# A change to a kernel

A Trainium2 kernel in raw Bass for eight cores. Each change is traced through the code before it is run; then its result is given, and at the end why.

## The inputs

From the reference program:

~~~python
D_MODEL = 2048
BATCH = 16
SEQ = 256
DEPTH = 1
DEC_BATCH = 8
DEC_SEQ = 1024
PAST_LEN = 512
GRID_W = 64
N_HEADS = 16
N_KV_HEADS = 4
HEAD_DIM = 128
ROPE_THETA = 10000.0
Q_BLOCK = 128
N_RET_HEADS = 8
RET_KEY_DIM = 128
RET_VAL_DIM = 256
RET_CHUNK = 128
D_FF = ((8 * D_MODEL // 3 + 255) // 256) * 256
EPS = 1e-6
ATTN_Q = N_HEADS * HEAD_DIM
ATTN_KV = N_KV_HEADS * HEAD_DIM
RET_QK = N_RET_HEADS * RET_KEY_DIM
RET_V = N_RET_HEADS * RET_VAL_DIM
IN_SPLITS = (ATTN_Q, ATTN_KV, ATTN_KV, RET_QK, RET_QK, RET_V, RET_V, D_MODEL, D_MODEL)
IN_OFFSETS = tuple(sum(IN_SPLITS[:i + 1]) for i in range(len(IN_SPLITS) - 1))
N_IN = sum(IN_SPLITS)
kernel_name = 'hybrid_gqa_retention_prefix_dit_step'
def setup_inputs(seed: int = 0) -> dict:
    key = jax.random.key(seed)
    ks = jax.random.split(key, 32)
    f32 = jnp.float32
    def nrm(k, shape, scale):
        return jax.random.normal(k, shape, f32) * scale
    base_decay = jnp.log(2.0 ** (5.0 + jnp.arange(N_RET_HEADS, dtype=f32)) - 1.0)
    return {
        'x_prompt': nrm(ks[0], (BATCH, SEQ, D_MODEL), 1.0),
        'x_sample': nrm(ks[1], (DEC_BATCH, DEC_SEQ, D_MODEL), 1.0),
        'cache_attn_k': nrm(ks[2], (DEC_BATCH, DEPTH, PAST_LEN, N_KV_HEADS, HEAD_DIM), 1.0),
        'cache_attn_v': nrm(ks[3], (DEC_BATCH, DEPTH, PAST_LEN, N_KV_HEADS, HEAD_DIM), 1.0),
        'state_ret_fwd': nrm(ks[4], (DEC_BATCH, DEPTH, N_RET_HEADS, RET_KEY_DIM, RET_VAL_DIM), 0.5),
        'state_ret_bwd': nrm(ks[5], (DEC_BATCH, DEPTH, N_RET_HEADS, RET_KEY_DIM, RET_VAL_DIM), 0.5),
        'c': nrm(ks[6], (DEC_BATCH, D_MODEL), 1.0),
        'c_ctx': nrm(ks[7], (D_MODEL,), 1.0),
        'norm_attn': 1.0 + nrm(ks[8], (DEPTH, D_MODEL), 0.01),
        'norm_ffn': 1.0 + nrm(ks[9], (DEPTH, D_MODEL), 0.01),
        'w_mod': nrm(ks[10], (DEPTH, D_MODEL, 6 * D_MODEL), 0.5 * D_MODEL ** -0.5),
        'b_mod': nrm(ks[11], (DEPTH, 6 * D_MODEL), 0.01),
        'w_in': nrm(ks[12], (DEPTH, D_MODEL, N_IN), D_MODEL ** -0.5),
        'q_norm': 1.0 + nrm(ks[13], (DEPTH, HEAD_DIM), 0.01),
        'k_norm': 1.0 + nrm(ks[14], (DEPTH, HEAD_DIM), 0.01),
        'ret_decay_fwd': base_decay[None, :] + nrm(ks[15], (DEPTH, N_RET_HEADS), 0.01),
        'ret_decay_bwd': base_decay[None, :] + nrm(ks[16], (DEPTH, N_RET_HEADS), 0.01),
        'ret_norm': 1.0 + nrm(ks[17], (DEPTH, RET_V), 0.01),
        'w_branch_attn': nrm(ks[18], (DEPTH, ATTN_Q, D_MODEL), ATTN_Q ** -0.5),
        'w_branch_ret': nrm(ks[19], (DEPTH, RET_V, D_MODEL), RET_V ** -0.5),
        'w_out': nrm(ks[20], (DEPTH, D_MODEL, D_MODEL), D_MODEL ** -0.5),
        'w_ffn_gate': nrm(ks[21], (DEPTH, D_MODEL, D_FF), D_MODEL ** -0.5),
        'w_ffn_up': nrm(ks[22], (DEPTH, D_MODEL, D_FF), D_MODEL ** -0.5),
        'w_ffn_down': nrm(ks[23], (DEPTH, D_FF, D_MODEL), D_FF ** -0.5),
        'final_norm': 1.0 + nrm(ks[24], (D_MODEL,), 0.01),
    }
~~~

## The kernel

This version passes the check below. Parts that the changes do not touch are left out, as marked.

~~~python
import math
import bisect
from contextlib import ExitStack
import numpy as np
import concourse.bass as bass
import concourse.mybir as mybir
# ... lines 7 to 12 stand in the diff
DFF = 5632
NIN = 13312
EPS = 1e-6
NTOK = 1536
NSLOT = 4
STOP = 99
SLOTE = 4096
# ... lines 20 to 26 stand in the diff
    t += [(0, 16, 5120 + 256 * i, 256) for i in range(32)]
    return t
def w_in_index(c0):
# ... lines 30 to 33 left out
    return 28 + (c0 - 5120) // 256
TILES = {
    "w_mod": [(0, 16, 256 * i, 256) for i in range(48)],
# ... lines 37 to 46 stand in the diff
    for (_, nk, _, nc_) in TILES[name]:
        offs.append(o)
        o += 128 * nk * nc_
    return offs, o
def pack_weight(name, W):
    W = np.asarray(W, dtype=np.float32)
    offs, total = tile_offsets(name)
    out = np.empty((total,), np.float32)
    for (r0, nk, c0, nc_), o in zip(TILES[name], offs):
        blk = W[r0:r0 + nk * 128, c0:c0 + nc_].reshape(nk, 128, nc_).transpose(1, 0, 2)
        out[o:o + 128 * nk * nc_] = blk.reshape(-1)
    return out
class Buf:
    __slots__ = ("name", "last_w", "readers", "excl", "by_eng")
    def __init__(self, name="", excl=False):
        self.name = name
        self.last_w = None
        self.readers = []
        self.excl = excl
        self.by_eng = {}
# ... lines 67 to 74 left out
        self.last = None
class Op:
    __slots__ = ("eng", "fn", "deps", "signal", "cnt", "dsem", "dval", "is_dma", "epoch", "idx", "cdep")
    def __init__(self, eng, fn, epoch, idx):
# ... lines 79 to 84 left out
        self.dsem = None
# ... lines 86 to 98 left out
class Kern:
    ENGS = ("pe", "act", "dve", "pool", "sp")
    def __init__(self, nc, stack):
# ... lines 102 to 104 left out
        self.sem = {e: stack.enter_context(nc.semaphore("s_" + e)) for e in self.ENGS}
# ... lines 106 to 118 left out
    def dsem(self, name, group=False, exempt=False):
        d = DSem(self.stack.enter_context(self.nc.semaphore("d_" + name)), name, group, exempt)
        self.dsems.append(d)
        return d
    def _adddep(self, op, d):
# ... lines 124 to 131 left out
        if d.is_dma:
            if op.is_dma and d.dsem is op.dsem and d.dsem.group:
# ... lines 134 to 177 left out
    def dma(self, queue, fn, dsem, reads=(), writes=(), is_out=False, bar=False):
# ... lines 179 to 181 left out
        o.dsem = dsem
        dsem.n += 1
        o.dval = 16 * dsem.n
        dsem.last = o
# ... lines 186 to 190 left out
    def flush(self):
# ... lines 192 to 198 left out
        for e in self.ENGS:
            h = self.h[e]
            known = self.known[e]
            for o in self.pending[e]:
                need = {}
                for d in o.deps:
                    if d.is_dma:
                        key, val = d.dsem.h, (16 * d.dsem.n if d.dsem.group else d.dval)
# ... lines 207 to 216 left out
                if o.is_dma:
                    ins.then_inc(o.dsem.h, 16)
# ... lines 219 to 221 left out
    def barrier(self):
        fin = {}
        for e in ("pe", "act", "dve", "pool"):
            o = self.lastop[e]
            if o is not None and not o.is_dma and o.epoch == self.epoch:
                o.signal = True
                fin[e] = o
        self.finals[self.epoch] = fin
        deps = list(fin.values())
        for d in self.dsems:
            if not d.exempt and d.last is not None:
                deps.append(d.last)
        self.flush()
        self.epoch += 1
        self.bar_deps = deps
        self.bar_pending = {"pe", "act", "dve", "sp"}
    def finish(self):
# ... lines 239 to 241 left out
        for o in self.out_dmas:
            if fin.get(o.dsem.h, 0) < o.dval:
                fin[o.dsem.h] = o.dval
        for key, val in fin.items():
            h.wait_ge(key, val)
def build():
    nc = bass.Bass("TRN2", target_bir_lowering=False)
    def din(name, shape):
        return nc.dram_tensor(name, list(shape), F32, kind="ExternalInput").ap()
    def dout(name, shape):
        return nc.dram_tensor(name, list(shape), F32, kind="ExternalOutput").ap()
    x_d = din("x", [NTOK, D])
# ... lines 254 to 258 left out
    ctab_d = din("ctab", [128, NCT])
# ... lines 260 to 264 left out
    def wt(nm, idx):
        (_, nk, _, nc_) = TILES[nm][idx]
        o = woffs[nm][idx]
# ... lines 268 to 273 stand in the diff
    nsf_d = dout("nsf", [2, 8, 128, 256])
    nsb_d = dout("nsb", [2, 8, 128, 256])
    with ExitStack() as st0:
        K = Kern(nc, st0)
        uniq = [0]
        def sbt(st, name, shape, dt):
            uniq[0] += 1
            return st.enter_context(nc.sbuf_tensor(f"sb_{name}_{uniq[0]}", list(shape), dt))
        def MM(out, lhsT, rhs, start, stop, reads, writes):
            K.op("pe", lambda: nc.tensor.matmul(out, lhsT=lhsT, rhs=rhs, start=start, stop=stop), reads, writes)
        def TRP(out, in_, ident, reads, writes):
            K.op("pe", lambda: nc.tensor.transpose(out, in_, ident), reads, writes)
        def ACT(out, in_, func, reads, writes, scale=1.0, bias=0.0, accum_out=None):
            if accum_out is None:
                K.op("act", lambda: nc.scalar.activation(out=out, in_=in_, func=func, bias=bias, scale=scale), reads, writes)
            else:
                K.op("act", lambda: nc.scalar.activation(out=out, in_=in_, func=func, bias=bias, scale=scale, accum_out=accum_out), reads, writes)
        def TS(out, in0, s1, s2, op0, op1, reads, writes):
            if s2 is None:
                K.op("dve", lambda: nc.vector.tensor_scalar(out=out, in0=in0, scalar1=s1, scalar2=None, op0=op0), reads, writes)
            else:
                K.op("dve", lambda: nc.vector.tensor_scalar(out=out, in0=in0, scalar1=s1, scalar2=s2, op0=op0, op1=op1), reads, writes)
        def TT(out, in0, in1, op, reads, writes):
            K.op("dve", lambda: nc.vector.tensor_tensor(out=out, in0=in0, in1=in1, op=op), reads, writes)
        def STT(out, in0, scalar, in1, op0, op1, reads, writes):
            K.op("dve", lambda: nc.vector.scalar_tensor_tensor(out=out, in0=in0, scalar=scalar, in1=in1, op0=op0, op1=op1), reads, writes)
        def CPV(out, in_, reads, writes):
            K.op("dve", lambda: nc.vector.tensor_copy(out=out, in_=in_), reads, writes)
        def CPA(out, in_, reads, writes):
            K.op("act", lambda: nc.scalar.copy(out=out, in_=in_), reads, writes)
# ... lines 304 to 310 stand in the diff
        sct = sbt(st0, "sct", [128, 16, 2], BF16)
# ... lines 312 to 324 stand in the diff
        cb = Buf("const")
        csem = K.dsem("const", group=True)
# ... lines 327 to 334 stand in the diff
        cvsem = K.dsem("cv")
        rot = {"mm": 0, "aux": 0, "tr": 0, "w": 0, "mm2": 0, "bo": 0}
        def bank(group):
            if group == "mm":
                i = rot["mm"] % 4
            elif group == "mm2":
                i = (0, 1, 5)[rot["mm2"] % 3]
            elif group == "bo":
                i = 2 + rot["bo"] % 2
            elif group == "aux":
                i = 4 + rot["aux"] % 2
            else:
                i = 6 + rot["tr"] % 2
            rot[group] += 1
            return pbk[i], pbb[i]
        def wload(parts):
            s = rot["w"] % NSLOT
            rot["w"] += 1
            for src, off in parts:
                ne = src.shape[1]
                DMA("pool", wsl[s][:, off:off + ne], src, wsem[s], [], [wbuf[s]])
            return wsl[s], wbuf[s]
        def wview(slot, off, nk, ncol):
            return slot[:, off:off + nk * ncol].rearrange("p (k n) -> p k n", k=nk)
# ... lines 359 to 365 stand in the diff
        if STOP <= -5:
            K.finish()
# ... lines 368 to 383 left out
        mb2 = Buf("mod2")
        modq = list(range(48 if STOP >= 0 else 0))
        def mod_step(n=1, bk_=None):
            for _ in range(n):
# ... lines 388 to 390 left out
                slot, wb = wload([(wt("w_mod", cblk), 0)])
                wv = wview(slot, 0, 16, 256)
# ... lines 393 to 402 left out
        def mod_flush():
            mod_step(len(modq))
            if not gsf_done[0]:
# ... lines 406 to 411 stand in the diff
                return
            k_ = min(n, 16 - (48 - len(modq)))
# ... lines 414 to 419 left out
        def col(t3, j, w):
            return t3[:, j, w:w + 1]
# ... lines 422 to 430 left out
        for seg in SEGS:
            if STOP < 1 or (STOP < 5 and seg["name"] == "P"):
                continue
            tok0, ntok, w, latent = seg["tok0"], seg["ntok"], seg["w"], seg["latent"]
# ... lines 435 to 441 stand in the diff
                with ExitStack() as st1:
                    xsl = [sbt(st1, f"xsl{i}", [128, D], F32) for i in range(2)]
                    xn = [sbt(st1, f"xn{i}", [128, D], BF16) for i in range(2)]
# ... lines 445 to 450 left out
                    def p1_A(t):
                        s = t % 2
                        DMA("sp", xsl[s][:], x_d[tok0 + t * 128: tok0 + (t + 1) * 128, :], xsem[s], [], [xb[s]])
# ... lines 454 to 485 left out
                K.barrier()
# ... lines 487 to 494 left out
                def acc_fm(bk, bkb, ncols, lhs_fn, rhs_fn, nk, reads_fn):
                    for k in range(nk):
                        MM(bk[:, 0:ncols], lhs_fn(k), rhs_fn(k), k == 0, k == nk - 1, reads_fn(k), [bkb])
                with ExitStack() as st2:
                  if STOP >= 2:
# ... lines 500 to 506 left out
                      t1_ = [sbt(st2, f"t1{i}", [128, 512], F32) for i in range(2)]
                      t2_ = [sbt(st2, f"t2{i}", [128, 512], F32) for i in range(2)]
                      nrm_i = [0]
# ... lines 510 to 515 stand in the diff
                          vout = sbt(st2, "vout", [128, 4, 512], F32)
                      kTb = [[Buf() for _ in range(12)] for _ in range(4)]
                      vb = [[Buf() for _ in range(2)] for _ in range(12)]
# ... lines 519 to 521 left out
                      rdb = [Buf(), Buf()]
                      pTb = [Buf() for _ in range(3)]
                      cksem = cvsem
                      def qk_norm_A(bk, bkb, normcol):
# ... lines 526 to 528 left out
                          sqt, rst, knt = sqt_[pi], rst_[pi], knt_[pi]
                          sqb, rsb, knb = sqb_[pi], rsb_[pi], knb_[pi]
# ... lines 531 to 536 left out
                      def qk_norm_B(pi, dst, dstbufs, tokc0, is_k_out=None):
                          n = 512
                          knt, t1, t2 = knt_[pi], t1_[pi], t2_[pi]
                          knb, t1b, t2b = knb_[pi], t1b_[pi], t2b_[pi]
# ... lines 541 to 548 stand in the diff
                              if is_k_out is not None:
                                  g = is_k_out
                                  tb_, tbb = bank("tr")
# ... lines 552 to 597 left out
                      if not latent:
                          DMA("sp", nk_d.rearrange("(t p) c -> p t c", p=128), kout[:], osem, [koutb], [], is_out=True)
# ... lines 600 to 611 left out
                      if not latent:
                          DMA("sp", nv_d.rearrange("(t p) c -> p t c", p=128), vout[:], osem, [voutb], [], is_out=True)
                      if latent:
                          DMA("pool", vall[:, 8:12, :], cv_d.rearrange("(c p) n -> p c n", p=128), cksem, [],
                              [vb[8 + c][jj] for c in range(4) for jj in range(2)], bar=True)
                          for c in range(4):
                              DMA("sp", cks[:], ck_d[c * 128:(c + 1) * 128, :], xsem[0], [], [ckb])
# ... lines 619 to 645 left out
                      def q_attn(g, j):
                          if True:
# ... lines 648 to 661 left out
                              for idx in range(len(steps)):
                                  hl, q0, qn, i, kc, nkc, un = steps[idx]
                                  if idx + 2 < len(steps):
                                      emit_st(idx + 2)
                                  ob, obb = obanks[un % 2]
# ... lines 667 to 671 left out
                                  MM(db[:, 0:qn], onesb[:], p_[:, 0:qn], i == 0, i == nkc - 1, [cb, pTb[idx % 3]], [dbb])
                                  if i == nkc - 1:
                                      head = 4 * g + hl
# ... lines 675 to 682 stand in the diff
                      q_proj_chain(*qtiles[0])
                      for qi_, (g, j) in enumerate(qtiles):
# ... lines 685 to 687 left out
                K.barrier()
                with ExitStack() as st3:
                  if STOP >= 3:
                      def two(name, shape, dt):
                          return [sbt(st3, f"{name}{i}", shape, dt) for i in range(2)]
# ... lines 693 to 705 left out
                      Sfb = sbt(st3, "Sfb", [128, 8, 256], BF16)
                      Sbb = sbt(st3, "Sbb", [128, 8, 256], BF16)
# ... lines 708 to 713 stand in the diff
                          if n is None:
                              return [Buf(), Buf()]
# ... lines 716 to 719 left out
                      sgb = [[[Buf() for _ in range(2)] for _ in range(2)] for _ in range(2)]
# ... lines 721 to 793 left out
                      def chain_gen(h):
                          pp = h % 2
                          for si, (c0, ncs) in enumerate(seg["seqs"]):
                              Sf, Sfx = S32[2 * si], S32b[2 * si]
                              Sb_, Sbx = S32[2 * si + 1], S32b[2 * si + 1]
                              if latent:
                                  DMA("sp", Sf[:], sf_d[h, :, :], ssem[2 * si], [], [Sfx])
                                  DMA("sp", Sb_[:], sb_d[h, :, :], ssem[2 * si + 1], [], [Sbx])
# ... lines 802 to 819 left out
                              if not latent:
                                  DMA("sp", nsf_d[si, h, :, :], Sf[:], ssem[2 * si], [Sfx], [], is_out=True)
                                  DMA("sp", nsb_d[si, h, :, :], Sb_[:], ssem[2 * si + 1], [Sbx], [], is_out=True)
# ... lines 823 to 851 left out
                          def tailB_fn(cp):
                              tb_, tbb = bank("tr")
                              tpv = tb_[:].bitcast(BF16)
                              for e2 in range(2):
                                  for e in range(2):
                                      TRP(tpv[:, (2 * e2 + e) * 128:(2 * e2 + e + 1) * 128], ont[e2][:, e * 128:(e + 1) * 128], identb[:],
                                          [onb[e2], cb], [tbb])
# ... lines 859 to 867 stand in the diff
                              nxt_ = head_fn(cp + 1) if cp + 1 < ncp else None
                              tailA_fn(cur, cp)
                              yield
# ... lines 871 to 876 stand in the diff
                      for h in range(8):
                          nxt = proj_gen(h + 1) if h + 1 < 8 else None
# ... lines 879 to 882 left out
                          if nxt is not None:
# ... lines 884 to 1047 stand in the diff
def _const_table():
    ct = np.zeros((128, NCT), np.float32)
# ... lines 1050 to 1081 left out
def kernel(x_prompt, x_sample, cache_attn_k, cache_attn_v, state_ret_fwd, state_ret_bwd, c, c_ctx,
# ... lines 1083 to 1085 left out
    x_prompt, x_sample = f(x_prompt), f(x_sample)
    ctab = _const_table()
# ... lines 1088 to 1094 stand in the diff
        "w_u": pack_weight("w_u", w_ffn_up[0]), "w_d": pack_weight("w_d", w_ffn_down[0]),
    }
# ... lines 1097 to 1139 left out
~~~

## The check

Each version is built for the chip and then run in the instruction-level simulator with its race detector on. The run must end, and the outputs must be finite and agree with the reference within bounds. A version can fail by a data race, a semaphore race, a deadlock, NaN or inf, wrong values, a read of memory that it has not written, or a refusal by the build. The simulator fills memory that was never written with NaN and refuses most reads of bytes that still belong to an earlier tile. The race detector takes semaphore waits and drains, with what follows from them, as order. Queue order serves between TensorE's matmuls and transposes, except in the row-tile case below; on another engine it does not order a compute instruction's write after an earlier compute instruction's read, whatever the distance. It also counts as data races, when nothing orders them, two engines on one PSUM bank and 32-partition quadrant, reads included; two matmuls from different row tiles of one tiling mode into one bank and quadrant; and two Pool instructions in which different Q7 cores both read or both write the same 16 partitions, the cores being counted from each operand's start partition. A wait on an engine's compute instruction covers its earlier compute instructions. Most reads of SBUF or PSUM bytes last written under another tensor's name are refused, padding included.

## Change 1, to the kernel above

~~~diff
--- before.py
+++ after.py
@@ -7,6 +7,7 @@
 from concourse.bass_utils import run_bass_kernel_spmd
 F32 = mybir.dt.float32
 BF16 = mybir.dt.bfloat16
+I32 = mybir.dt.int32
 AF = mybir.ActivationFunctionType
 ALU = mybir.AluOpType
 D = 2048
@@ -20,7 +21,6 @@
 PC_BMOD, PC_NA, PC_NF, PC_FN, PC_RN, PC_C, PC_CC, PC_QN, PC_KN, PC_DF, PC_DB, NPC = 0, 96, 112, 128, 144, 160, 176, 192, 193, 194, 202, 210
 CT_ID, CT_RM, CT_DF, CT_MF, CT_DB, CT_MB, CT_I2, CT_XF, CT_XB, CT_ZF, CT_ZB, CT_COS, CT_SIN, NCT = (
     0, 128, 256, 384, 512, 640, 768, 896, 1024, 1152, 1153, 1154, 2178, 3202)
-FFN_GROUPS = [(0, 5), (5, 5), (10, 4), (14, 4), (18, 4)]
 def _w_in_tiles():
     t = [(0, 16, 256 * i, 256) for i in range(12)]
     t += [(0, 16, 3072 + 128 * i, 128) for i in range(16)]
@@ -37,10 +37,10 @@
     "w_in": _w_in_tiles(),
     "w_ba": [(0, 16, 256 * i, 256) for i in range(8)],
     "w_br": [(0, 16, 256 * i, 256) for i in range(8)],
-    "w_out": [(0, 16, 256 * i, 256) for i in range(8)],
+    "w_out": [(1024 * kc, 8, 512 * n, 512) for n in range(4) for kc in range(2)],
     "w_g": [(0, 16, 256 * i, 256) for i in range(22)],
     "w_u": [(0, 16, 256 * i, 256) for i in range(22)],
-    "w_d": [(256 * tl0, 2 * ntl, 256 * cgo, 256) for (tl0, ntl) in FFN_GROUPS for cgo in range(8)],
+    "w_d": [(1024 * kc, 8 if kc < 5 else 4, 512 * n, 512) for n in range(4) for kc in range(6)],
 }
 def tile_offsets(name):
     offs, o = [], 0
@@ -268,6 +268,10 @@
         return wflat[nm][o:o + 128 * nk * nc_].rearrange("(p e) -> p e", p=128)
     def win_t(c0):
         return wt("w_in", w_in_index(c0))
+    fnr_d = din("fnr", [D])
+    oas_d = nc.dram_tensor("oas", [16, 128, NTOK], BF16, kind="Internal").ap()
+    ors_d = nc.dram_tensor("ors", [16, 128, NTOK], BF16, kind="Internal").ap()
+    grow_d = nc.dram_tensor("grow", [4, D], F32, kind="Internal").ap()
     y_d = dout("y", [NTOK, D])
     nk_d = dout("nk", [512, 512])
     nv_d = dout("nv", [512, 512])
@@ -304,7 +308,7 @@
         def DMA(queue, out, in_, dsem, reads, writes, is_out=False, bar=False):
             eng = nc.sync if queue == "sp" else nc.gpsimd
             K.dma(queue, lambda: eng.dma_start(out=out, in_=in_), dsem, reads, writes, is_out=is_out, bar=bar)
-        ctab = sbt(st0, "ctab", [128, NCT], F32)
+        ctab = sbt(st0, "ctab", [128, CT_COS], F32)
         pcol = sbt(st0, "pcol", [128, NPC], F32)
         identb = sbt(st0, "identb", [128, 128], BF16)
         onesb = sbt(st0, "onesb", [128, 128], BF16)
@@ -312,13 +316,12 @@
         modt = sbt(st0, "modt", [128, 96, 2], F32)
         gsa = sbt(st0, "gsa", [128, 16, 2], F32)
         gsf = sbt(st0, "gsf", [128, 16, 2], F32)
+        gstage = sbt(st0, "gstage", [128, 4, 16], F32)
         lg = sbt(st0, "lg", [128, 16], F32)
         gch = sbt(st0, "gch", [128, 16], F32)
         zt = sbt(st0, "zt", [128, 16], F32)
         tmp16 = sbt(st0, "tmp16", [128, 16], F32)
         wsl = [sbt(st0, f"wsl{i}", [128, SLOTE], BF16) for i in range(NSLOT)]
-        oaT = sbt(st0, "oaT", [128, 16, 1024], BF16)
-        orT = sbt(st0, "orT", [128, 16, 1024], BF16)
         pbk = [st0.enter_context(nc.psum_tensor(f"pbk{i}", [128, 512], F32)) for i in range(8)]
         pbb = [Buf(f"pbk{i}", excl=True) for i in range(8)]
         ident = ctab[:, CT_ID:CT_ID + 128]
@@ -327,8 +330,15 @@
         mb = Buf("mod")
         wbuf = [Buf(f"w{i}") for i in range(NSLOT)]
         wsem = [K.dsem(f"w{i}", exempt=True) for i in range(NSLOT)]
-        oab = [[Buf() for _ in range(2)] for _ in range(16)]
-        orb = [[Buf() for _ in range(8)] for _ in range(16)]
+        oasb = [[Buf() for _ in range(3)] for _ in range(16)]
+        orsb = [[Buf() for _ in range(3)] for _ in range(16)]
+        growb = Buf()
+        oaS = [sbt(st0, f"oaS{i}", [128, 512], BF16) for i in range(2)]
+        oaSb = [Buf(), Buf()]
+        spsem = [K.dsem(f"sp{i}") for i in range(4)]
+        ldsem = [K.dsem("ldo"), K.dsem("ldr")]
+        grsem = K.dsem("grow")
+        bcsem = [K.dsem("bc0"), K.dsem("bc1")]
         osem = K.dsem("out")
         xsem = [K.dsem("x0"), K.dsem("x1")]
         ssem = [K.dsem(f"st{i}") for i in range(4)]
@@ -359,7 +369,7 @@
         def rstd_from(dst, src, n, reads, writes):
             ACT(dst, src, AF.Ln, reads, writes, scale=1.0 / n, bias=EPS)
             ACT(dst, dst, AF.Exp, writes, writes, scale=-0.5)
-        DMA("sp", ctab[:], ctab_d[:, :], csem, [], [cb])
+        DMA("sp", ctab[:], ctab_d[:, 0:CT_COS], csem, [], [cb])
         DMA("sp", pcol[:], pcols_d[:, :], csem, [], [cb])
         K.op("dve", lambda: nc.vector.memset(onesb[:], 1.0), [], [cb])
         CPA(identb[:], ident, [cb], [cb])
@@ -406,6 +416,11 @@
                 gsf_done[0] = True
                 for w in range(2):
                     STT(gsf[:, :, w], modt[:, 64:80, w], 1.0, pcol[:, PC_NF:PC_NF + 16], ALU.add, ALU.mult, [mb2, cb], [mb2])
+                for w in range(2):
+                    for gi, c0 in ((0, 32), (1, 80)):
+                        gsrc = gstage[:, 2 * w + gi, :]
+                        TS(gsrc, modt[:, c0:c0 + 16, w], 0.5 if gi == 0 else 1.0, None, ALU.mult, None, [mb2], [mb2])
+                        DMA("sp", grow_d[2 * w + gi, :].rearrange("(k p) -> p k", p=128), gsrc, grsem, [mb2], [growb])
         gsa_done = [False]
         def mod_first(n):
             if gsa_done[0]:
@@ -435,7 +450,7 @@
             ntile = ntok // 128
             nblk = ntok // 512
             with ExitStack() as stS:
-                hT = sbt(stS, "hT", [128, 16, 1024], BF16)
+                hT = sbt(stS, "hT", [128, 16, ntok], BF16)
                 hTb = [[Buf() for _ in range(16)] for _ in range(8)]
                 def hreads(k, nb):
                     return [hTb[4 * nb + i][k] for i in range(4)]
@@ -510,6 +525,9 @@
                       pT = [sbt(st2, f"pT{i}", [128, 512], BF16) for i in range(3)]
                       rdt = [sbt(st2, f"rdt{i}", [128, 512], F32) for i in range(2)]
                       if latent:
+                          csn = sbt(st2, "csn", [128, 2, 1024], F32)
+                          csb = Buf()
+                          DMA("sp", csn[:], ctab_d[:, CT_COS:CT_COS + 2048].rearrange("p (a t) -> p a t", a=2), cvsem, [], [csb], bar=True)
                           cks = sbt(st2, "cks", [128, 512], F32)
                       else:
                           kout = sbt(st2, "kout", [128, 4, 512], F32)
@@ -541,8 +559,8 @@
                           if latent:
                               ab2, abb2 = bank("aux")
                               MM(ab2[:, 0:n], ctab[:, CT_RM:CT_RM + 128], knt[:], True, True, [knb, cb], [abb2])
-                              TT(t1[:], knt[:], ctab[:, CT_COS + tokc0:CT_COS + tokc0 + n], ALU.mult, [knb, cb], [t1b])
-                              TT(t2[:], ab2[:, 0:n], ctab[:, CT_SIN + tokc0:CT_SIN + tokc0 + n], ALU.mult, [abb2, cb], [t2b])
+                              TT(t1[:], knt[:], csn[:, 0, tokc0:tokc0 + n], ALU.mult, [knb, csb], [t1b])
+                              TT(t2[:], ab2[:, 0:n], csn[:, 1, tokc0:tokc0 + n], ALU.mult, [abb2, csb], [t2b])
                               TT(dst, t1[:], t2[:], ALU.add, [t1b, t2b], dstbufs)
                           else:
                               CPA(dst, knt[:], [knb], dstbufs)
@@ -675,8 +693,10 @@
                                       rd_ = rdt[un % 2]
                                       K.op("dve", lambda db=db, qn=qn, rd_=rd_: nc.vector.reciprocal(out=rd_[:, 0:qn], in_=db[:, 0:qn]),
                                            [dbb], [rdb[un % 2]])
-                                      TT(oaT[:, head, q0:q0 + qn], ob[:, 0:qn], rd_[:, 0:qn], ALU.mult, [obb, rdb[un % 2]],
-                                         [oab[head][q0 // 512]])
+                                      os_, osb = oaS[un % 2], oaSb[un % 2]
+                                      TT(os_[:, 0:qn], ob[:, 0:qn], rd_[:, 0:qn], ALU.mult, [obb, rdb[un % 2]], [osb])
+                                      DMA("sp", oas_d[head, :, tok0 + q0:tok0 + q0 + qn], os_[:, 0:qn], spsem[un % 2], [osb],
+                                          [oasb[head][(tok0 + q0) // 512]])
                               if latent:
                                   mod_step(1)
                       qtiles = [(g, j) for g in range(4) for j in range(2)]
@@ -708,6 +728,8 @@
                       S32 = [sbt(st3, f"S32_{i}", [128, 256], F32) for i in range(4)]
                       sc = [sbt(st3, f"sc{i}", [128, 512], BF16) for i in range(2)]
                       ont = [sbt(st3, f"ont{i}", [128, 256], BF16) for i in range(2)]
+                      orS = two("orS", [128, 2, 1024], BF16)
+                      orSb = [Buf(), Buf()]
                       st6 = sbt(st3, "st6", [128, 2, 6], F32)
                       mv = sbt(st3, "mv", [128, 2, 4], F32)
                       def twob(n=None):
@@ -859,9 +881,9 @@
                               for e2 in range(2):
                                   c = cp * 2 + e2
                                   for e in range(2):
-                                      STT(orT[:, 2 * h + e, c * 128:(c + 1) * 128], tpv[:, (2 * e2 + e) * 128:(2 * e2 + e + 1) * 128],
+                                      STT(orS[pp][:, e, c * 128:(c + 1) * 128], tpv[:, (2 * e2 + e) * 128:(2 * e2 + e + 1) * 128],
                                           pcol[:, PC_RN + 2 * h + e:PC_RN + 2 * h + e + 1], sgT[pp][:, e, c * 128:(c + 1) * 128],
-                                          ALU.mult, ALU.mult, [tbb, cb, sgb[pp][e][c // 4]], [orb[2 * h + e][c]])
+                                          ALU.mult, ALU.mult, [tbb, cb, sgb[pp][e][c // 4]], [orSb[pp]])
                           ncp = nchunk // 2
                           cur = head_fn(0)
                           for cp in range(ncp):
@@ -871,6 +893,9 @@
                               tailB_fn(cp)
                               yield
                               cur = nxt_
+                          for e in range(2):
+                              DMA("sp", ors_d[2 * h + e, :, tok0:tok0 + ntok], orS[pp][:, e, 0:ntok], spsem[2 + pp], [orSb[pp]],
+                                  [orsb[2 * h + e][(tok0 + i * 512) // 512] for i in range(nblk)])
                       g0 = proj_gen(0)
                       for _ in g0:
                           pass
@@ -884,164 +909,153 @@
                               for _ in nxt:
                                   pass
                 K.barrier()
-            with ExitStack() as st4:
-              if STOP >= 4:
-                  xT = sbt(st4, "xT", [128, 16, 512], F32)
-                  hB = sbt(st4, "hB", [128, 16, 512], BF16)
-                  mT = sbt(st4, "mT", [128, 16, 512], BF16)
-                  iot = [sbt(st4, f"iot{i}", [128, D], F32) for i in range(2)]
-                  tA = sbt(st4, "tA", [128, 2, 512], F32)
-                  sgu = [sbt(st4, f"sgu{i}", [128, 2, 512], BF16) for i in range(2)]
-                  sga, sgr = sgu[0], sgu[1]
-                  rs4 = sbt(st4, "rs4", [128, 512], F32)
-                  tmpf2 = [sbt(st4, f"tmpf{i}", [128, 512], F32) for i in range(2)]
-                  tB = tmpf2[0]
-                  sq4 = [sbt(st4, f"sq4_{i}", [128, 512], BF16) for i in range(2)]
-                  xTb = [Buf() for _ in range(16)]
-                  hBb = [Buf() for _ in range(16)]
-                  mTb = [Buf() for _ in range(16)]
-                  iob = [Buf(), Buf()]
-                  rsb4 = Buf()
-                  tmpb2 = [Buf(), Buf()]
-                  tBb = tmpb2[0]
-                  tAb = [Buf(), Buf()]
-                  sgub = [Buf(), Buf()]
-                  sgab, sgrb = sgub[0], sgub[1]
-                  sq4b = [Buf(), Buf()]
-                  sqi = [0]
-                  ioi = [0]
-                  def sumsq_sq(j):
-                      s = sqi[0] % 2
-                      sqi[0] += 1
-                      ACT(sq4[s][:], xT[:, j, :], AF.Square, [xTb[j]], [sq4b[s]])
-                      return s
-                  def sumsq_mm(s, first, last, ssbk, ssbb):
-                      MM(ssbk[:], onesb[:], sq4[s][:], first, last, [sq4b[s], cb], [ssbb])
-                  def sumsq_chunk(j, first, last, ssbk, ssbb):
-                      sumsq_mm(sumsq_sq(j), first, last, ssbk, ssbb)
-                  mod_flush()
-                  for tb in range(nblk):
-                      t0 = tok0 + tb * 512
-                      l0 = tb * 512
-                      for t in range(4):
-                          s = ioi[0] % 2
-                          ioi[0] += 1
-                          DMA("sp", iot[s][:], x_d[t0 + t * 128: t0 + (t + 1) * 128, :], xsem[s], [], [iob[s]])
-                          for k4 in range(4):
-                              tb_, tbb = bank("tr")
-                              for kk in range(4):
-                                  k = k4 * 4 + kk
-                                  TRP(tb_[:, kk * 128:(kk + 1) * 128], iot[s][:, k * 128:(k + 1) * 128], ident, [iob[s], cb], [tbb])
-                              dst = xT[:, k4 * 4:(k4 + 1) * 4, t * 128:(t + 1) * 128]
-                              src = tb_[:].rearrange("p (k t) -> p k t", k=4)
-                              if k4 % 2 == 0:
-                                  CPA(dst, src, [tbb], [xTb[k4 * 4 + i] for i in range(4)])
-                              else:
-                                  CPV(dst, src, [tbb], [xTb[k4 * 4 + i] for i in range(4)])
-                      ssbk, ssbb = pbk[5], pbb[5]
-                      for j in range(16):
-                          sumsq_chunk(j, j == 0, j == 15, ssbk, ssbb)
-                      rstd_from(rs4[:], ssbk[:], D, [ssbb], [rsb4])
-                      for j in range(16):
-                          STT(tmpf2[j % 2][:], xT[:, j, :], col(gsa, j, w), rs4[:], ALU.mult, ALU.mult, [xTb[j], mb, rsb4], [tmpb2[j % 2]])
-                          ACT(hB[:, j, :], tmpf2[j % 2][:], AF.Identity, [tmpb2[j % 2], mb], [hBb[j]], bias=col(modt, j, w))
-                      for cg in range(8):
-                          slot, wb = wload([(win_t(9216 + 256 * cg), 0)])
+                with ExitStack() as st4:
+                      reg = sbt(st4, "reg", [128, 44, 512], BF16)
+                      mT = sbt(st4, "mT", [128, 16, 512], BF16)
+                      x1 = sbt(st4, "x1", [128, 4, D], F32)
+                      bc = [sbt(st4, f"bc{i}", [128, D], F32) for i in range(2)]
+                      xnn = [sbt(st4, f"xnn{i}", [128, D], BF16) for i in range(2)]
+                      sga = sbt(st4, "sga", [128, 2, 512], F32)
+                      sgr = sbt(st4, "sgr", [128, 2, 512], F32)
+                      sgu = sga[:].rearrange("p a b -> p (a b)").bitcast(BF16).rearrange("p (a b c) -> p a b c", a=2, b=2)
+                      tA = sbt(st4, "tA", [128, 2, 512], F32)
+                      tB = [sbt(st4, f"tB{i}", [128, 512], F32) for i in range(2)]
+                      st = sbt(st4, "st", [128, 4, 8], F32)
+                      sti = sbt(st4, "sti", [128, 4, 2], I32)
+                      regb = [Buf() for _ in range(44)]
+                      mTb = [Buf() for _ in range(16)]
+                      x1b = [[Buf() for _ in range(4)] for _ in range(4)]
+                      bcb = [Buf(), Buf()]
+                      xnb4 = [Buf(), Buf()]
+                      sgab, sgrb, tAb, tBb = ([Buf(), Buf()] for _ in range(4))
+                      stb4 = [Buf() for _ in range(4)]
+                      rotB = [0]
+                      def tmpf():
+                          i = rotB[0] % 2
+                          rotB[0] += 1
+                          return tB[i], tBb[i]
+                      def rsqrt(t):
+                          b = [stb4[t]]
+                          x_, h_, y_, u_ = (st[:, t, i:i + 1] for i in (4, 5, 6, 7))
+                          TT(st[:, t, 4:6], st[:, t, 0:2], st[:, t, 2:4], ALU.add, b, b)
+                          TT(x_, st[:, t, 4:5], st[:, t, 5:6], ALU.add, b, b)
+                          TS(x_, x_, 1.0 / D, EPS, ALU.mult, ALU.add, b, b)
+                          TS(h_, x_, -0.5, None, ALU.mult, None, b, b)
+                          TS(sti[:, t, 0:1], x_.bitcast(I32), 1, None, ALU.arith_shift_right, None, b, b)
+                          TS(y_.bitcast(I32), sti[:, t, 0:1], -1.0, 1597463007.0, ALU.mult, ALU.add, b, b)
+                          for _ in range(3):
+                              TT(u_, y_, y_, ALU.mult, b, b)
+                              TS(u_, u_, h_, 1.5, ALU.mult, ALU.add, b, b)
+                              TT(y_, y_, u_, ALU.mult, b, b)
+                          return y_
+                      def sumsq(t, n):
+                          ACT(xnn[t % 2][:, n * 512:(n + 1) * 512], x1[:, t, n * 512:(n + 1) * 512], AF.Square, [x1b[t][n]],
+                              [stb4[t], xnb4[t % 2]], accum_out=st[:, t, n:n + 1])
+                      def gate(cg, e, ho, dst, dstb, slot, wb, tb):
                           wv = wview(slot, 0, 16, 256)
-                          for e in range(2):
-                              bk, bkb = bank("mm")
-                              acc_fm(bk, bkb, 512, lambda k: wv[:, k, e * 128:(e + 1) * 128], lambda k: hB[:, k, :], 16, lambda k: [wb, hBb[k]])
-                              ACT(sga[:, e, :], bk[:], AF.Sigmoid, [bkb], [sgab])
-                          slot, wb = wload([(win_t(11264 + 256 * cg), 0)])
-                          wv = wview(slot, 0, 16, 256)
-                          for e in range(2):
-                              bk, bkb = bank("mm")
-                              acc_fm(bk, bkb, 512, lambda k: wv[:, k, e * 128:(e + 1) * 128], lambda k: hB[:, k, :], 16, lambda k: [wb, hBb[k]])
-                              ACT(sgr[:, e, :], bk[:], AF.Sigmoid, [bkb], [sgrb])
-                          slot, wb = wload([(wt("w_ba", cg), 0)])
-                          wv = wview(slot, 0, 16, 256)
-                          for e in range(2):
-                              bk, bkb = bank("mm")
-                              acc_fm(bk, bkb, 512, lambda k: wv[:, k, e * 128:(e + 1) * 128], lambda k: oaT[:, k, l0:l0 + 512], 16,
-                                     lambda k: [wb, oab[k][tb]])
-                              TT(tA[:, e, :], bk[:], sga[:, e, :], ALU.mult, [bkb, sgab], [tAb[e]])
-                          slot, wb = wload([(wt("w_br", cg), 0)])
-                          wv = wview(slot, 0, 16, 256)
-                          for e in range(2):
-                              bk, bkb = bank("mm")
-                              acc_fm(bk, bkb, 512, lambda k: wv[:, k, e * 128:(e + 1) * 128], lambda k: orT[:, k, l0:l0 + 512], 16,
-                                     lambda k: [wb] + [orb[k][4 * tb + i] for i in range(4)])
-                              TT(tB[:], bk[:], sgr[:, e, :], ALU.mult, [bkb, sgrb], [tBb])
-                              TT(mT[:, 2 * cg + e, :], tA[:, e, :], tB[:], ALU.add, [tAb[e], tBb], [mTb[2 * cg + e]])
-                      pend = None
-                      for cg in range(8):
-                          slot, wb = wload([(wt("w_out", cg), 0)])
-                          wv = wview(slot, 0, 16, 256)
-                          for e in range(2):
-                              j = 2 * cg + e
-                              bk, bkb = bank("mm")
-                              acc_fm(bk, bkb, 512, lambda k: wv[:, k, e * 128:(e + 1) * 128], lambda k: mT[:, k, :], 16, lambda k: [wb, mTb[k]])
-                              if pend is not None:
-                                  sumsq_mm(pend[0], pend[1] == 0, False, ssbk, ssbb)
-                              STT(xT[:, j, :], bk[:], col(modt, 32 + j, w), xT[:, j, :], ALU.mult, ALU.add, [bkb, mb2, xTb[j]], [xTb[j]])
-                              pend = (sumsq_sq(j), j)
-                      sumsq_mm(pend[0], False, True, ssbk, ssbb)
-                      rstd_from(rs4[:], ssbk[:], D, [ssbb], [rsb4])
-                      for j in range(16):
-                          STT(tmpf2[j % 2][:], xT[:, j, :], col(gsf, j, w), rs4[:], ALU.mult, ALU.mult, [xTb[j], mb2, rsb4], [tmpb2[j % 2]])
-                          ACT(hB[:, j, :], tmpf2[j % 2][:], AF.Identity, [tmpb2[j % 2], mb2], [hBb[j]], bias=col(modt, 48 + j, w))
-                      for gi, (tl0, ntl) in enumerate(FFN_GROUPS):
-                          nch = 2 * ntl
-                          for ti in range(ntl):
-                              c0 = 256 * (tl0 + ti)
-                              slot, wb = wload([(wt("w_g", tl0 + ti), 0)])
+                          bk, bkb = bank("mm")
+                          acc_fm(bk, bkb, 512, lambda k: wv[:, k, e * 128:(e + 1) * 128], lambda k: hT[:, k, tb * 512:(tb + 1) * 512], 16,
+                                 lambda k: [wb] + hreads(k, tb))
+                          ACT(dst[:, e, :], bk[:], AF.Tanh, [bkb], [dstb[e]], scale=0.5)
+                      mod_flush()
+                      fnb_src = fnr_d.partition_broadcast(128)
+                      for tb in range(nblk):
+                          t0 = tok0 + tb * 512
+                          blk = t0 // 512
+                          for t in range(4):
+                              DMA("sp", x1[:, t, :], x_d[t0 + t * 128: t0 + (t + 1) * 128, :], xsem[t % 2], [], x1b[t])
+                          DMA("sp", reg[:, 0:16, :], oas_d[:, :, t0:t0 + 512].rearrange("k p t -> p k t"), ldsem[0],
+                              [oasb[k][blk] for k in range(16)], regb[0:16])
+                          DMA("sp", reg[:, 16:32, :], ors_d[:, :, t0:t0 + 512].rearrange("k p t -> p k t"), ldsem[1],
+                              [orsb[k][blk] for k in range(16)], regb[16:32])
+                          DMA("sp", bc[0][:], grow_d[2 * w, :].partition_broadcast(128), bcsem[0], [growb], [bcb[0]])
+                          DMA("sp", bc[1][:], grow_d[2 * w + 1, :].partition_broadcast(128), bcsem[1], [growb], [bcb[1]])
+                          for cg in range(8):
+                              slot, wb = wload([(win_t(9216 + 256 * cg), 0)])
+                              for e in range(2):
+                                  gate(cg, e, 0, sga, sgab, slot, wb, tb)
+                              slot, wb = wload([(win_t(11264 + 256 * cg), 0)])
+                              for e in range(2):
+                                  gate(cg, e, 1, sgr, sgrb, slot, wb, tb)
+                              for src, r0 in (("w_ba", 0), ("w_br", 16)):
+                                  slot, wb = wload([(wt(src, cg), 0)])
+                                  wv = wview(slot, 0, 16, 256)
+                                  for e in range(2):
+                                      bk, bkb = bank("mm")
+                                      acc_fm(bk, bkb, 512, lambda k: wv[:, k, e * 128:(e + 1) * 128], lambda k: reg[:, r0 + k, :], 16,
+                                             lambda k: [wb, regb[r0 + k]])
+                                      if r0 == 0:
+                                          STT(tA[:, e, :], sga[:, e, :], 1.0, bk[:], ALU.add, ALU.mult, [bkb, sgab[e]], [tAb[e]])
+                                      else:
+                                          tb2, tb2b = tmpf()
+                                          STT(tb2[:], sgr[:, e, :], 1.0, bk[:], ALU.add, ALU.mult, [bkb, sgrb[e]], [tb2b])
+                                          TT(mT[:, 2 * cg + e, :], tA[:, e, :], tb2[:], ALU.add, [tAb[e], tb2b], [mTb[2 * cg + e]])
+                          for n in range(4):
+                              ns = slice(n * 512, (n + 1) * 512)
+                              ws = [wload([(wt("w_out", 2 * n + kc), 0)]) for kc in range(2)]
+                              wvs = [wview(s_, 0, 8, 512) for s_, _ in ws]
+                              for t in range(4):
+                                  bk, bkb = bank("mm")
+                                  acc_fm(bk, bkb, 512, lambda k: mT[:, k, t * 128:(t + 1) * 128], lambda k: wvs[k // 8][:, k % 8, :], 16,
+                                         lambda k: [ws[k // 8][1], mTb[k]])
+                                  tb2, tb2b = tmpf()
+                                  TT(tb2[:], bk[:], bc[0][:, ns], ALU.mult, [bkb, bcb[0]], [tb2b])
+                                  TT(x1[:, t, ns], x1[:, t, ns], tb2[:], ALU.add, [x1b[t][n], tb2b], [x1b[t][n]])
+                                  sumsq(t, n)
+                          DMA("sp", bc[0][:], fnb_src, bcsem[0], [], [bcb[0]])
+                          for t in range(4):
+                              y_ = rsqrt(t)
+                              TS(xnn[t % 2][:], x1[:, t, :], y_, None, ALU.mult, None, x1b[t] + [stb4[t]], [xnb4[t % 2]])
+                              for k8 in range(2):
+                                  tb_, tbb = bank("tr")
+                                  tpv = tb_[:].bitcast(BF16)
+                                  for kk in range(8):
+                                      k = k8 * 8 + kk
+                                      TRP(tpv[:, kk * 128:(kk + 1) * 128], xnn[t % 2][:, k * 128:(k + 1) * 128], identb[:], [xnb4[t % 2], cb], [tbb])
+                                  for kk in range(8):
+                                      k = k8 * 8 + kk
+                                      dst = mT[:, k, t * 128:(t + 1) * 128]
+                                      src = tpv[:, kk * 128:(kk + 1) * 128]
+                                      if k8 == 0:
+                                          ACT(dst, src, AF.Identity, [tbb, mb2], [mTb[k]], scale=col(gsf, k, w), bias=col(modt, 48 + k, w))
+                                      else:
+                                          TS(dst, src, col(gsf, k, w), col(modt, 48 + k, w), ALU.mult, ALU.add, [tbb, mb2], [mTb[k]])
+                          for ti in range(22):
+                              slot, wb = wload([(wt("w_g", ti), 0)])
                               wv = wview(slot, 0, 16, 256)
-                              su = sgu[ti % 2]
+                              su = sgu[:, ti % 2]
                               for e in range(2):
                                   bk, bkb = bank("mm")
-                                  acc_fm(bk, bkb, 512, lambda k: wv[:, k, e * 128:(e + 1) * 128], lambda k: hB[:, k, :], 16, lambda k: [wb, hBb[k]])
-                                  ACT(su[:, e, :], bk[:], AF.Silu, [bkb], [sgub[ti % 2]])
-                              slot, wb = wload([(wt("w_u", tl0 + ti), 0)])
+                                  acc_fm(bk, bkb, 512, lambda k: wv[:, k, e * 128:(e + 1) * 128], lambda k: mT[:, k, :], 16, lambda k: [wb, mTb[k]])
+                                  ACT(su[:, e, :], bk[:], AF.Silu, [bkb], [sgab[ti % 2]])
+                              slot, wb = wload([(wt("w_u", ti), 0)])
                               wv = wview(slot, 0, 16, 256)
                               for e in range(2):
                                   ci = 2 * ti + e
                                   bk, bkb = bank("mm")
-                                  acc_fm(bk, bkb, 512, lambda k: wv[:, k, e * 128:(e + 1) * 128], lambda k: hB[:, k, :], 16, lambda k: [wb, hBb[k]])
-                                  TT(mT[:, ci, :], bk[:], su[:, e, :], ALU.mult, [bkb, sgub[ti % 2]], [mTb[ci]])
-                          r0 = 256 * tl0
-                          lastg = gi == len(FFN_GROUPS) - 1
-                          pend = None
-                          for cgo in range(8):
-                              slot, wb = wload([(wt("w_d", 8 * gi + cgo), 0)])
-                              wv = wview(slot, 0, nch, 256)
-                              for e in range(2):
-                                  j = 2 * cgo + e
-                                  bk, bkb = bank("mm")
-                                  acc_fm(bk, bkb, 512, lambda k: wv[:, k, e * 128:(e + 1) * 128], lambda k: mT[:, k, :], nch, lambda k: [wb, mTb[k]])
-                                  if pend is not None:
-                                      sumsq_mm(pend[0], pend[1] == 0, False, ssbk, ssbb)
-                                  STT(xT[:, j, :], bk[:], col(modt, 80 + j, w), xT[:, j, :], ALU.mult, ALU.add, [bkb, mb2, xTb[j]], [xTb[j]])
-                                  if lastg:
-                                      pend = (sumsq_sq(j), j)
-                          if lastg:
-                              sumsq_mm(pend[0], False, True, ssbk, ssbb)
-                      rstd_from(rs4[:], ssbk[:], D, [ssbb], [rsb4])
-                      for j in range(16):
-                          STT(xT[:, j, :], xT[:, j, :], pcol[:, PC_FN + j:PC_FN + j + 1], rs4[:], ALU.mult, ALU.mult, [xTb[j], cb, rsb4], [xTb[j]])
-                      for t in range(4):
-                          s = ioi[0] % 2
-                          ioi[0] += 1
-                          for j4 in range(4):
-                              tb_, tbb = bank("tr")
-                              for jj in range(4):
-                                  j = j4 * 4 + jj
-                                  TRP(tb_[:, jj * 128:(jj + 1) * 128], xT[:, j, t * 128:(t + 1) * 128], ident, [xTb[j], cb], [tbb])
-                              if j4 % 2 == 0:
-                                  CPA(iot[s][:, j4 * 512:(j4 + 1) * 512], tb_[:], [tbb], [iob[s]])
-                              else:
-                                  CPV(iot[s][:, j4 * 512:(j4 + 1) * 512], tb_[:], [tbb], [iob[s]])
-                          DMA("sp", y_d[t0 + t * 128: t0 + (t + 1) * 128, :], iot[s][:], xsem[s], [iob[s]], [], is_out=True)
-            K.barrier()
+                                  acc_fm(bk, bkb, 512, lambda k: wv[:, k, e * 128:(e + 1) * 128], lambda k: mT[:, k, :], 16, lambda k: [wb, mTb[k]])
+                                  TT(reg[:, ci, :], bk[:], su[:, e, :], ALU.mult, [bkb, sgab[ti % 2]], [regb[ci]])
+                          for n in range(4):
+                              ns = slice(n * 512, (n + 1) * 512)
+                              bks = [(pbk[4 * (n % 2) + t], pbb[4 * (n % 2) + t]) for t in range(4)]
+                              for kc in range(6):
+                                  nk = 8 if kc < 5 else 4
+                                  slot, wb = wload([(wt("w_d", 6 * n + kc), 0)])
+                                  wv = wview(slot, 0, nk, 512)
+                                  for t in range(4):
+                                      for kk in range(nk):
+                                          k = 8 * kc + kk
+                                          MM(bks[t][0][:], reg[:, k, t * 128:(t + 1) * 128], wv[:, kk, :], k == 0, k == 43, [wb, regb[k]], [bks[t][1]])
+                              for t in range(4):
+                                  tb2, tb2b = tmpf()
+                                  TT(tb2[:], bks[t][0][:], bc[1][:, ns], ALU.mult, [bks[t][1], bcb[1]], [tb2b])
+                                  TT(x1[:, t, ns], x1[:, t, ns], tb2[:], ALU.add, [x1b[t][n], tb2b], [x1b[t][n]])
+                                  sumsq(t, n)
+                          for t in range(4):
+                              y_ = rsqrt(t)
+                              STT(x1[:, t, :], x1[:, t, :], y_, bc[0][:], ALU.mult, ALU.mult, x1b[t] + [stb4[t], bcb[0]], x1b[t])
+                              DMA("sp", y_d[t0 + t * 128: t0 + (t + 1) * 128, :], x1[:, t, :], xsem[t % 2], x1b[t], [], is_out=True)
+                      K.barrier()
         K.finish()
         print(f"[kernel] ops={K.nops} waits={K.nwait}", flush=True)
     return nc
@@ -1088,7 +1102,7 @@
     def cols(v):
         return np.asarray(v, np.float32).reshape(-1, 128).T
     shared = {
-        "ctab": ctab,
+        "ctab": ctab, "fnr": f(final_norm),
         "w_mod": pack_weight("w_mod", w_mod[0]), "w_in": pack_weight("w_in", w_in[0]),
         "w_ba": pack_weight("w_ba", w_branch_attn[0]), "w_br": pack_weight("w_br", w_branch_ret[0]),
         "w_out": pack_weight("w_out", w_out[0]), "w_g": pack_weight("w_g", w_ffn_gate[0]),
~~~

### Trace

1. Hunks in order.
- Header: `I32` added, `FFN_GROUPS` removed. `w_out` becomes 8 tiles of 8×512, `w_d` 24 tiles of 8 or 4 by 512.
- DRAM: input `fnr`, Internal `oas`, `ors`, `grow`.
- st0: `ctab` cut to 1154 columns, `gstage` added, `oaT`/`orT` removed, `oaS` ×2 added. New semaphores: `spsem` ×4, `ldsem` ×2, `grsem`, `bcsem` ×2.
- `mod_flush`: four scaled columns go to `grow_d`.
- st2: `csn` is loaded on `cvsem`. Attention output goes through `oaS` to `oas_d`.
- st3: `orS` ×2 spill to `ors_d`.
- st4: rewritten with token-major `x1`, `reg` with 44 chunks, `mT`, `bc`, `xnn`, aliased `sgu`, and an integer rsqrt. Banks 0-7 serve `w_d`. The `x1` loads and `y` stores use `xsem[t % 2]`.
- Host: `fnr` added.

2. Tile sizes. `w_out` index `2*n+kc` matches the list order (n outer, kc inner): rows 1024·kc, 8 chunks. `w_d` index `6*n+kc` has rows to 5·1024+4·128 = 5632 = DFF. Each slot holds 8·512 = 4096 = `SLOTE`; the last holds 2048. At kc=5, k runs 40..43, and `stop` falls at 43. Counts agree.

3. Space in st4, bytes per partition.
- st0 as printed: 4616+840+256+256+64+768+128+128+256+4·64+32768+2048 = 42384.
- `hT` for ntok=1024 is 32768, sum 75152.
- st4: 45056+16384+32768+16384+8192+4096+4096+4096+4096+128+32 = 135328. Total 210480 against about 212,800.
- Old phase: st0 printed 113808 plus 32768+16384+16384+16384+4096+4096+2048+4096+2048 = 98304, total 212112. The old one passed with the hidden st0 tensors, and the new sum is 1632 lower. Hidden `stS` tensors are not visible. st3 gains 8192 for `orS` and 2048 for `oaS`, and loses 65536.

4. `ctab[:, 0:CT_COS]`: `CT_ZB` is column 1153, the last one kept. The printed rotary readers moved to `csn[:, 0, ...]` and `csn[:, 1, ...]`. tokc0=512, n=512 ends at 1024, in bounds.

5. `grow`. `gstage[:, 2*w+gi, :]` is written by DVE under `mb2`, and the DMA reads `mb2`. All four DMAs write `growb`, so each waits for the previous one: values 16, 32, 48, 64 come in order. The 0.5 belongs to tanh gating: (tanh(z/2)+1)·0.5 = sigmoid(z), applied after `w_out`, which is linear. The values are right.

6. `oaS`. For unit un, the TT into `oaS[un%2]` waits for the reading DMA of un-2. `spsem[un%2]` therefore has one transfer in flight: un=0 gives 16, and un=2 starts only after that wait and gives 32. Closed by `[osb]` as both TT write and DMA read.

7. `ors`. Per head two DMAs share `spsem[2+pp]`, e=0 at 16 and e=1 at 32. Can a wait for 16 exist? The next writer of `orS[pp]` has both as readers and needs the larger, 32. Loads of `ors_d` come after `K.barrier()`, which includes `d.last` of this non-exempt semaphore. No intermediate value decides an order.

8. Integer rsqrt. The shift reads an int32 view into `sti`. Then -1·i+1597463007 in fp32 rounds by at most some tens of units, which is negligible for a seed. h=-0.5x, u=y²·h+1.5, y=y·u, three times: Newton's step is correct. `st[:, t, 0:4]` is written by four `sumsq` accumulators before the first read. The source `x1` and `xnn` are each tracked.

9. `sgu` aliasing. Each bf16 half [2,512] is 2048 bytes, exactly `sga[:, a, :]`, and `sgab[ti%2]` names that half. In bounds, and under the same tensor.

10. PSUM in `w_d`. n even uses banks 0-3, n odd 4-7, each with `pbb`. First `start` is k==0 for each t, in different banks, so open groups do not clear each other. `TRP` outputs fill 8·128 bf16 = 2048 bytes, one bank. The following block's `mm` use of 0-3 is tracked by the same `pbb`.

11. `csn` and `vall`. `csn` is issued on sp with `cvsem`, value 16. `vall` is issued on the Pool queue with `cksem = cvsem`, value 32. They write different Bufs, `csb` and `vb`. The first rotary TT needs `csb`, a wait for cv ≥ 16. What makes `vall` follow `csn`? The printed dependencies give only the earlier barrier, `bar=True`, plus Pool weight loads through four slots; none reads `csb`. If both can be in flight, increments of `vall` can help meet 16. The Trainium skill's DMA page says exactly this: two DMAs in flight on one semaphore let a wait pass before the first has landed. A serialisation by semaphore in `K.dma` would close it.

12. Does `K.dma` do so? Printed: `o.dsem = dsem`, `dsem.n += 1`, `o.dval = 16 * dsem.n`, `dsem.last = o`. Lines 179-181 and 186-190 are left out. The printed use of `last` is in `barrier`. `group` waits for the total instead. No printed line orders two DMAs of one non-group semaphore.

13. The same shape in st4. `DMA("sp", x1[:, t, :], ..., xsem[t % 2], [], x1b[t])`: t=0 gives V, t=2 gives V+16 on `xsem[0]`, with Bufs `x1b[0]` and `x1b[2]`. The old code had `iot[s]` with `iob[s]`, so t=2 waited for the readers of t=0; that order is gone with the removed block. The TT for t=0, n=0 waits `xsem[0]` ≥ V, and t=2 increments `xsem[0]` too. Sharing the sp queue does not by itself order the completions of t=0 and t=2, since completion is not FIFO per issuing engine.

14. The stores to `y_d` repeat it: t=0 and t=2 share `xsem[0]`, and the next tb's load into `x1[:, 0, :]` waits for the store of t=0 by its intermediate value.

15. Weighing. Arithmetic, indices and space hold on the printed lines. Three places wait on an intermediate value of a semaphore that a second transfer shares: `cvsem`, `xsem` loads, `xsem` stores. The last is a wait that different increments can meet, detectable on every schedule unless the unseen part of `K.dma` serialises. A semaphore race is forecast, with that hidden part as the main doubt.

Verdict before the run: it fails with a semaphore race (chance of passing: 32 in 100).

### Result

The version was refused by the build.

~~~text
ValueError: Your last dimension for grow ap.ap=[[1, 128], [128, 16]] isn't contiguous! This results in O(n) DMAs for 1 element each. Fix or silence with `dma_start(..., allow_slow_non_contiguous=True)` or `with nc.allow_non_contiguous_dma(reason=...)`, which add [1, 1] padding
  line 1058, in build: K.barrier()
  line 234, in barrier: self.flush()
  line 216, in flush: ins = o.fn()
  line 310, in <lambda>: K.dma(queue, lambda: eng.dma_start(out=out, in_=in_), dsem, reads, writes, is_out=is_out, bar=bar)
~~~

## Trying a fix

The build refuses a DMA whose `grow` side is `[[1, 128], [128, 16]]`: 128 entries at step 1, then 16 at step 128. The new store in `mod_flush` brings this about. `grow_d[2 * w + gi, :].rearrange("(k p) -> p k", p=128)` puts p outside and k inside, so consecutive elements of a `gstage` row lie 128 floats apart in DRAM, and each needs its own descriptor. The refusal comes at `K.barrier()` because `flush` calls the deferred lambdas there. A repair can supply rows of 128 consecutive p. Permuting the later broadcast loads would only move the step of 128 there, and the offered flag would merely silence the refusal. One transpose of the 64 `gstage` columns gives 64 such rows. The other printed DRAM views keep a contiguous last dimension.

~~~diff
--- before.py
+++ after.py
@@ -318,4 +318,5 @@
         gsf = sbt(st0, "gsf", [128, 16, 2], F32)
         gstage = sbt(st0, "gstage", [128, 4, 16], F32)
+        growT = sbt(st0, "growT", [64, 128], F32)
         lg = sbt(st0, "lg", [128, 16], F32)
         gch = sbt(st0, "gch", [128, 16], F32)
@@ -334,4 +335,5 @@
         orsb = [[Buf() for _ in range(3)] for _ in range(16)]
         growb = Buf()
+        growTb = Buf()
         oaS = [sbt(st0, f"oaS{i}", [128, 512], BF16) for i in range(2)]
         oaSb = [Buf(), Buf()]
@@ -421,5 +423,8 @@
                         gsrc = gstage[:, 2 * w + gi, :]
                         TS(gsrc, modt[:, c0:c0 + 16, w], 0.5 if gi == 0 else 1.0, None, ALU.mult, None, [mb2], [mb2])
-                        DMA("sp", grow_d[2 * w + gi, :].rearrange("(k p) -> p k", p=128), gsrc, grsem, [mb2], [growb])
+                gtk, gtb = bank("tr")
+                TRP(gtk[0:64, 0:128], gstage[:].rearrange("p a b -> p (a b)"), ident, [mb2, cb], [gtb])
+                CPV(growT[:], gtk[0:64, 0:128], [gtb], [growTb])
+                DMA("sp", grow_d.rearrange("r (k p) -> (r k) p", p=128), growT[:], grsem, [growTb], [growb])
         gsa_done = [False]
         def mod_first(n):
~~~

Column 16·(2w+gi)+k of `gstage` becomes row 16·r+k of `growT`, exactly where `grow_d` keeps that chunk, and both DMA sides end in 128 contiguous floats. `gtb`, `growTb` and `growb` order transpose, copy, store and loads. The new tensor adds 512 bytes per partition to the traced 210480, below about 212,800 unless left-out tensors fill the rest. The main risk is a hidden second fault: overlapping transfers on `xsem` or `cvsem`, if `K.dma` does not order them. Chance of passing: 57 in 100.

The patched version stopped with an error in the simulator.

~~~text
RuntimeError: Attempt to update semaphore #126 d_cv in software dma but it must start at 0 and instead its value is 16
~~~

### A second try, on top of the first

The build's refusal is gone, and a fault that it hid shows. `d_cv` stands at 16 when a software DMA first uses it, where it must be 0. `csn` is a single `sp` load on `cvsem`, worth 16; `vall` then goes out from `pool` on `cksem = cvsem`. Step 11 saw this sharing, as a race. `csn` needs a semaphore that only `sp` DMAs use. `ssem[0]` serves: its other printed transfers lie in other phases, beyond barriers. No other printed semaphore mixes the queues. The slip of one count for separate transfers recurs where steps 13 and 14 place it: tiles t and t+2 of `x1` share `xsem[t % 2]`, and no printed line orders them. `ssem[t]` gives each tile its own count, with load, store and next load in a chain.

~~~diff
--- before.py
+++ after.py
@@ -533,5 +533,5 @@
                           csn = sbt(st2, "csn", [128, 2, 1024], F32)
                           csb = Buf()
-                          DMA("sp", csn[:], ctab_d[:, CT_COS:CT_COS + 2048].rearrange("p (a t) -> p a t", a=2), cvsem, [], [csb], bar=True)
+                          DMA("sp", csn[:], ctab_d[:, CT_COS:CT_COS + 2048].rearrange("p (a t) -> p a t", a=2), ssem[0], [], [csb], bar=True)
                           cks = sbt(st2, "cks", [128, 512], F32)
                       else:
@@ -969,5 +969,5 @@
                           blk = t0 // 512
                           for t in range(4):
-                              DMA("sp", x1[:, t, :], x_d[t0 + t * 128: t0 + (t + 1) * 128, :], xsem[t % 2], [], x1b[t])
+                              DMA("sp", x1[:, t, :], x_d[t0 + t * 128: t0 + (t + 1) * 128, :], ssem[t], [], x1b[t])
                           DMA("sp", reg[:, 0:16, :], oas_d[:, :, t0:t0 + 512].rearrange("k p t -> p k t"), ldsem[0],
                               [oasb[k][blk] for k in range(16)], regb[0:16])
@@ -1060,5 +1060,5 @@
                               y_ = rsqrt(t)
                               STT(x1[:, t, :], x1[:, t, :], y_, bc[0][:], ALU.mult, ALU.mult, x1b[t] + [stb4[t], bcb[0]], x1b[t])
-                              DMA("sp", y_d[t0 + t * 128: t0 + (t + 1) * 128, :], x1[:, t, :], xsem[t % 2], x1b[t], [], is_out=True)
+                              DMA("sp", y_d[t0 + t * 128: t0 + (t + 1) * 128, :], x1[:, t, :], ssem[t], x1b[t], [], is_out=True)
                       K.barrier()
         K.finish()
~~~

`cvsem` now serves only the Pool load and is 0 at its first use. On each `ssem[t]` the store follows readers that waited for the load, and the next load waits for the store, so one transfer is outstanding. `barrier` covers `ssem` between phases, since it is not exempt. No semaphore or byte is added. What stays open is a later fault the stop hid: values of the integer rsqrt, or a race in the left-out code. Chance of passing: 70 in 100.

The patched version passed the check.

The pass bears out the contiguous store and the count for `csn` apart from the Pool load's; the patched version was not run on a chip. The patch cures both faults. It gives up no printed overlap and keeps the change whole. Moving the `x1` loads and `y_d` stores to `ssem[t]` was not tested alone. Whether `xsem[t % 2]` would have raced rests on the left-out lines of `K.dma`, so that hunk may be precaution.

## Why change 1 failed

In raw Bass, as here, the builder refuses a DMA whose last dimension is strided, unless that is explicitly allowed. The rule comes from the message. The Trainium skill's DMA page gives the cost behind it: a strided last dimension lowers to one descriptor per element. Before the change no printed line stored anything this way: the gates were read in SBUF as columns, `col(modt, 32 + j, w)` and `col(modt, 80 + j, w)`.

The second rule is that a semaphore must be 0 when a software DMA first uses it. The second run's message states it, and the same page asks for a dedicated semaphore that is 0 at its first DMA use. Before the change the printed code used `cvsem` for the Pool load of `vall` alone, so the rule held.

On a chip. The build refuses this version, so no program exists and nothing reaches a chip.

The trace in hindsight. Step 5 fell short. It followed `growb` and the semaphore values 16 to 64, but did not expand the store's `rearrange` into steps and counts. It called the values right, and a DMA with right values and order can still be refused.

Steps 11 to 14 looked at the sharing of `cvsem` and `xsem[t % 2]`. For `cvsem` step 11 found the right pair of transfers, one on `sp` and one on Pool, but weighed only a race. The second run stopped on the rule about the value at the first software DMA. A serialisation in `K.dma`, the main doubt of step 15, would not have met that rule: with `csn` complete, the count is 16 when `vall` first uses it. No run showed the forecast semaphore race. The patched version removes all three sharings at once, which fits the suspicion about `xsem` but does not prove it.

Step 15 ranked a run-time fault first without checking that every new DMA pattern builds. The byte sums in step 3 recount correctly.

To carry over. When a change adds a DMA with a `rearrange`, write out the step and count of each dimension on both sides. A strided last dimension is refused by this builder unless it is explicitly allowed, so check this before any semaphore analysis. Then list the queues that use each semaphore: one that an `sp` DMA has already raised, and that is not 0 again, cannot serve a Pool DMA for the first time.
